# A change to a kernel

A Trainium2 kernel in Tile. Each change is traced through the code before it is run; then its result is given, and at the end why.

## The inputs

From the reference program:

~~~python
D_MODEL = 1024
BATCH = 1
SEQ = 512
DEPTH = 1
N_HEADS = 8
HEAD_DIM = 64
V_DIM = 2 * HEAD_DIM
QK_WIDTH = N_HEADS * 2 * HEAD_DIM
ATTN_WIDTH = N_HEADS * V_DIM
LRU_WIDTH = D_MODEL
LRU_BLOCKS = 8
LRU_BLOCK = LRU_WIDTH // LRU_BLOCKS
CONV_WIDTH = 4
LRU_C = 8.0
D_FF = 4 * D_MODEL
N_BUCKETS = 32
MAX_DISTANCE = 128
Q_BLOCK = 128
EPS = 1e-6
IN_WIDTH = 3 * QK_WIDTH // 2 * 0 + QK_WIDTH + QK_WIDTH + ATTN_WIDTH + 2 * LRU_WIDTH + 2 * D_MODEL
kernel_name = 'hybrid_diffattn_rglru_gated_block'
_drawn_inputs = setup_inputs
def setup_inputs(seed: int = 0) -> dict:
    key = jax.random.key(seed)
    ks = jax.random.split(key, 24)
    f32 = jnp.float32
    nrm = lambda k, shape, scale: jax.random.normal(k, shape, f32) * scale
    gain = lambda k, shape: 1.0 + 0.05 * jax.random.normal(k, shape, f32)
    x = jax.random.normal(ks[0], (BATCH, SEQ, D_MODEL), f32)
    u = jax.random.uniform(ks[15], (DEPTH, LRU_WIDTH), f32, minval=0.9, maxval=0.999)
    a0 = u ** (1.0 / LRU_C)
    lru_lambda = jnp.log(a0) - jnp.log1p(-a0)
    return {
        'x': x,
        'norm_mix_g': gain(ks[1], (DEPTH, D_MODEL)),
        'w_in': nrm(ks[2], (DEPTH, D_MODEL, IN_WIDTH), D_MODEL ** -0.5),
        'q_norm_g': gain(ks[3], (DEPTH, HEAD_DIM)),
        'k_norm_g': gain(ks[4], (DEPTH, HEAD_DIM)),
        'lambda_q1': nrm(ks[5], (DEPTH, HEAD_DIM), 0.1),
        'lambda_k1': nrm(ks[6], (DEPTH, HEAD_DIM), 0.1),
        'lambda_q2': nrm(ks[7], (DEPTH, HEAD_DIM), 0.1),
        'lambda_k2': nrm(ks[8], (DEPTH, HEAD_DIM), 0.1),
        'subln_g': gain(ks[9], (DEPTH, V_DIM)),
        'conv_w': nrm(ks[10], (DEPTH, CONV_WIDTH, LRU_WIDTH), CONV_WIDTH ** -0.5),
        'conv_b': nrm(ks[11], (DEPTH, LRU_WIDTH), 0.02),
        'w_rg_a': nrm(ks[12], (DEPTH, LRU_BLOCKS, LRU_BLOCK, LRU_BLOCK), LRU_BLOCK ** -0.5),
        'b_rg_a': nrm(ks[13], (DEPTH, LRU_BLOCKS, LRU_BLOCK), 0.02),
        'w_rg_x': nrm(ks[14], (DEPTH, LRU_BLOCKS, LRU_BLOCK, LRU_BLOCK), LRU_BLOCK ** -0.5),
        'b_rg_x': nrm(ks[16], (DEPTH, LRU_BLOCKS, LRU_BLOCK), 0.02),
        'lru_lambda': lru_lambda,
        'w_proj_attn': nrm(ks[17], (DEPTH, ATTN_WIDTH, D_MODEL), ATTN_WIDTH ** -0.5),
        'w_proj_rnn': nrm(ks[18], (DEPTH, LRU_WIDTH, D_MODEL), LRU_WIDTH ** -0.5),
        'w_out': nrm(ks[19], (DEPTH, D_MODEL, D_MODEL), D_MODEL ** -0.5),
        'norm_mlp_g': gain(ks[20], (DEPTH, D_MODEL)),
        'w_up': nrm(ks[21], (DEPTH, D_MODEL, D_FF), D_MODEL ** -0.5),
        'w_down': nrm(ks[22], (DEPTH, D_FF, D_MODEL), D_FF ** -0.5),
        'rel_bias': nrm(ks[23], (N_BUCKETS, N_HEADS), 0.5),
    }
def setup_inputs(seed=0):
    import zlib
    import numpy as np
    out = dict(_drawn_inputs(seed))
    spreads = {}
    factors = {'k_norm_g': 2.701, 'lambda_q1': 64.0, 'lambda_k2': 3.396, 'b_rg_a': 64.0, 'b_rg_x': 39.255}
    for name, (base, spread) in spreads.items():
        noise = np.random.default_rng([zlib.crc32(name.encode()), seed]).standard_normal(out[name].shape)
        drawn = base * np.exp(spread * noise) if base else spread * noise
        out[name] = __import__('jax').numpy.asarray(drawn.astype(out[name].dtype))
    for name, factor in factors.items():
        out[name] = (out[name] * factor).astype(out[name].dtype)
    return out
~~~

## The kernel

This version passes the check below. Parts that the changes do not touch are left out, as marked.

~~~python
import math
from contextlib import ExitStack
import numpy as np
import concourse.bass as bass
import concourse.tile as tile
from concourse import mybir
from concourse.masks import make_identity
from concourse._compat import with_exitstack
F32 = mybir.dt.float32
F32R = mybir.dt.float32r
I32 = mybir.dt.int32
AF = mybir.ActivationFunctionType
ALU = mybir.AluOpType
AX = mybir.AxisListType
ORDER = mybir.DependencyInfo(mybir.DependencyClass.NoSync, mybir.DependencyReason.DATA)
P = 128
S = 512
DM = 1024
NT = S // P
KT = DM // P
NH = 8
DFF = 4096
EPS = 1e-6
LAMBDA_INIT = 0.8 - 0.6 * math.exp(0.0)
NBUCKET = 32
TW = 640
MASKED = -1e30
C_CW, C_CB, C_BA, C_BX, C_LM, C_QG, C_KG, C_SG, C_G1, C_G2 = 0, 32, 40, 48, 56, 64, 65, 66, 67, 75
NSM = 83
@with_exitstack
def tile_block(ctx: ExitStack, tc: tile.TileContext, x, w_in, w_rga, w_rgx, w_pa, w_pr, w_o,
               w_up, w_dn, rel_bias, smalls, lamv, onehot, out):
    nc = tc.nc
    cp = ctx.enter_context(tc.tile_pool(name="cp", bufs=1))
    dp = ctx.enter_context(tc.tile_pool(name="dp", bufs=1, space=bass.MemoryType.DRAM))
    wp = ctx.enter_context(tc.tile_pool(name="wp", bufs=3))
    hp = ctx.enter_context(tc.tile_pool(name="hp", bufs=1))
    sm = ctx.enter_context(tc.tile_pool(name="sm", bufs=4))
    es_ps = ExitStack()
    def psum_pool(name):
        es_ps.close()
        return es_ps.enter_context(tc.tile_pool(name=name, bufs=1, space=bass.MemoryType.PSUM, reuse_waits="tile"))
# ... lines 43 to 45 left out
    class InOrder:
        def __init__(self, engine):
            self.engine = engine
        def __getattr__(self, op):
            f = getattr(self.engine, op)
            def go(*a, **k):
                ins = f(*a, **k)
                i = ins.ins if hasattr(ins, "ins") else ins
                if self.engine in last:
                    tc.add_manual_dep(i, last[self.engine], ORDER, reason="order")
                last[self.engine] = i.name
                return ins
            return go
    V, A, G, T = InOrder(nc.vector), InOrder(nc.scalar), InOrder(nc.gpsimd), nc.tensor
    def psum(tag):
        return pp.tile([P, 512], F32, tag=tag, name=tag, bufs=nb[tag])
    slots = [4]
    class Weights:
        def __init__(self, ahead, raws):
            self.reqs, self.raw, self.units = [], [], []
            self.pos, self.done, self.ahead, self.raws = 0, 0, ahead, raws
        def cols(self, w, c0, k0=0, n=KT):
            for k0 in range(k0, k0 + n, 4):
                self.reqs.append((w[k0 * P:(k0 + 4) * P, c0:c0 + 256], 4))
            return self
        def fetch(self):
            while len(self.raw) < min(len(self.reqs), len(self.units) + self.raws):
                src, a = self.reqs[len(self.raw)]
                raw = wp.tile([P, a, 1024 // a], F32, tag="wraw", name="wraw", bufs=2)
                nc.sync.dma_start(raw, src.rearrange("(k p) c -> p k c", p=P))
                self.raw.append(raw)
        def cast(self, pool=None):
            assert pool or slots[0] > 0
            slots[0] -= 0 if pool else 1
            self.fetch()
            n = len(self.units)
            raw, a = self.raw[n], self.reqs[n][1]
            hi, lo = ((pool or wp).tile([P, a, 1024 // a], F32R, tag=t, name=t, bufs=2 if pool else 4) for t in ("whi", "wlo"))
            A.copy(hi, raw)
            V.tensor_tensor(out=lo, in0=raw, in1=hi.bitcast(F32), op=ALU.subtract)
            self.raw[n] = None
            self.units.append((hi, lo))
            self.fetch()
        def pump(self):
            if slots[0] > 0 and len(self.units) < min(len(self.reqs), self.pos + self.ahead):
                self.cast()
        def get(self):
            if len(self.units) == self.pos:
                self.cast()
            self.pos += 1
            return self.units[self.pos - 1]
        def free(self):
            slots[0] += 1
    def mm3(o, l, r, first, last):
        T.matmul(o, l[0], r[0], start=first, stop=False)
        T.matmul(o, l[0], r[1], start=False, stop=False)
        T.matmul(o, l[1], r[0], start=False, stop=last)
    def split(hi, lo, src, scale=None):
        if scale is None:
            A.copy(hi, src)
            V.tensor_tensor(out=lo, in0=src, in1=hi.bitcast(F32), op=ALU.subtract)
        else:
            A.activation(hi, src, AF.Copy, scale=scale)
            V.scalar_tensor_tensor(out=lo, in0=src, scalar=scale, in1=hi.bitcast(F32), op0=ALU.mult, op1=ALU.subtract)
    def cols_proj(ws, acts, done, by_col=False, nu=2):
        kn = 4 * nu
        going.append(1)
        if by_col:
            us, ps = [ws.get() for _ in range(nu)], []
            for c in range(2):
                cs = slice(c * P, (c + 1) * P)
                ps.append(psum("acc"))
                for k in range(kn):
                    hi, lo = us[k // 4]
                    mm3(ps[c], (hi[:, k % 4, cs], lo[:, k % 4, cs]), acts(k), k == 0, k == kn - 1)
                    if k % 4 == 3:
                        if c == 1:
                            ws.free()
                        else:
                            ws.pump()
                        if c + k == kn:
                            done(ps)
                            going.pop()
                        yield 2.6
            return
        ps = [psum("acc"), psum("acc")]
        for u in range(nu):
            hi, lo = ws.get()
            for k in range(4):
                kk = 4 * u + k
                r = acts(kk)
                for c in range(2):
                    cs = slice(c * P, (c + 1) * P)
                    mm3(ps[c], (hi[:, k, cs], lo[:, k, cs]), r, kk == 0, kk == kn - 1)
                if k == 3:
                    ws.free()
                if kk == kn - 1:
                    done(ps)
                    going.pop()
                ws.pump()
                yield 1.3
    def run(g):
        for _ in g:
            pass
    owed, going = [0.0], []
    def fill_in(filler, amount):
        owed[0] += amount
        while owed[0] > 0:
            got = next(filler, None)
            if got is None:
                owed[0] = 0.0
                break
            owed[0] -= got
    def chain(*gs):
        for g in gs:
            yield from g
    ident = cp.tile([P, P], F32, name="ident")
    make_identity(nc, ident)
    ones = cp.tile([P, 1], F32, name="ones")
    G.memset(ones, 1.0)
    warm = cp.tile([P, 1], F32, name="warm")
    A.activation(warm, ones, AF.Tanh)
    mhalf = cp.tile([P, 16], F32, name="mhalf")
    G.memset(mhalf, -0.5)
    def rstd_of(dst, ss, n, width):
        t = sm.tile([P, width], F32, tag="ms", name="ms")
        V.tensor_scalar(out=t, in0=ss, scalar1=1.0 / n, scalar2=EPS, op0=ALU.mult, op1=ALU.add)
        G.tensor_tensor(out=dst, in0=t, in1=mhalf[:, :width], op=ALU.pow)
    hT = [hp.tile([P, KT, S], F32R, tag=f"hT{j}", name=f"hT{j}") for j in range(2)]
    smt = cp.tile([P, NSM], F32, name="smt")
    def h_act(k):
        return hT[0][:, k, :], hT[1][:, k, :]
    def h_tok(k, t):
        ts = slice(t * P, (t + 1) * P)
        return hT[0][:, k, ts], hT[1][:, k, ts]
    def tok_proj(bank, ws, t):
        b = bank[:, 256 * (t % 2):256 * (t % 2) + 256]
        for k in range(KT):
            w = ws[k // 4]
            mm3(b, h_tok(k, t), (w[0][:, k % 4, :], w[1][:, k % 4, :]), k == 0, k == KT - 1)
            if t == NT - 1 and k % 4 == 3:
                wa.free()
        wa.pump()
    OQ, OK_, OV, OX, OG, OGA, OGR = (j * DM for j in range(7))
# ... lines 190 to 209 left out
    actp = es_act.enter_context(tc.tile_pool(name="actp", bufs=16, side="right", reuse_waits="tile"))
    def unit(name, dt=F32R):
        return actp.tile([P, 2, S], dt, tag="unit", name=name)
    def gate_out(dst, j, ps, rb=None):
        u = unit("gate", F32)
        for c in range(2):
            src = ps[c]
            if rb is not None:
                src = u[:, c, :]
                V.tensor_tensor(out=src, in0=ps[c], in1=rb, op=ALU.mult)
            A.activation(u[:, c, :], src, AF.Tanh, scale=0.5)
            dst[2 * j + c] = u[:, c, :]
    with tc.tile_pool(name="p1", bufs=1) as p1:
        on = p1.tile([P, P], F32, name="on")
        G.memset(on, 1.0)
        zero = p1.tile([P, 256], F32R, name="zero")
# ... lines 226 to 229 left out
        ssq = p1.tile([P, S], F32, name="ssq")
        xT = p1.tile([P, KT, S], F32, name="xT")
        hu = [p1.tile([P, KT, S], F32R, name=f"hu{z}", tag=f"hu{z}") for z in range(2)]
        raws = [[(wp if u else p1).tile([P, 4, 256], F32, name="wraw", tag="wraw", bufs=2) for u in range(2)] for z in range(2)]
# ... lines 234 to 242 left out
        ws = [[[wp.tile([P, 4, 256], F32R, tag=t, name=t, bufs=4) for t in ("whi", "wlo")] for u in range(2)] for z in range(2)]
        ps = [[psum("at"), psum("at")] for z in range(2)]
        for k0, k1 in pieces:
            u, kk = k0 // 4, slice(k0 % 4, (k1 - 1) % 4 + 1)
            for k in range(k0, k1):
                split(hu[0][:, k, :], hu[1][:, k, :], xT[:, k, :], smt[:, C_G1 + k:C_G1 + k + 1])
                if k == k0:
                    for z in range(2):
                        split(ws[z][u][0][:, kk, :], ws[z][u][1][:, kk, :], raws[z][u][:, kk, :])
            for k in range(k0, k1):
                sq = ssq if k == 0 else p1.tile([P, S], F32, tag="sq", name="sq", bufs=2)
# ... lines 254 to 256 left out
        def two(k):
            for z in range(2):
                for c in range(2):
                    w = ws[z][k // 4]
                    cs = slice(c * P, (c + 1) * P)
                    mm3(ps[z][c], (w[0][:, k % 4, cs], w[1][:, k % 4, cs]), (hu[0][:, k, :], hu[1][:, k, :]), k == 0, k == KT - 1)
        for k in range(5):
            two(k)
        slots[0] = 2
        wa.cast()
        pr = psum("at")
        for t in range(NT):
            T.matmul(pr[:, t:t + 1], ssq[:, t * P:(t + 1) * P], ones, start=True, stop=True)
        rs = sm.tile([P, NT], F32, tag="rs4", name="rs4")
        rstd_of(rs, pr[:, :NT], DM, NT)
        dg = p1.tile([P, S], F32, name="dg", tag="sq", bufs=2)
        for t in range(NT):
            A.activation(dg[:, t * P:(t + 1) * P], ident, AF.Copy, scale=rs[:, t:t + 1])
        two(5)
        wa.cast()
        rb = p1.tile([P, S], F32, name="rb")
        gu = cols_proj(wa, lambda k: (hu[0][:, k, :], hu[1][:, k, :]), lambda ps: gate_out(tga, 2, ps, rb))
        pb = psum("acc")
        T.matmul(pb, on, dg, start=True, stop=True)
# ... lines 281 to 284 left out
        for k in range(KT + 1):
            if k < KT:
                (G if k % 3 == 1 else V).tensor_tensor(out=xT[:, k, :], in0=xT[:, k, :], in1=rb, op=ALU.mult)
            if k > 0:
                split(hT[0][:, k - 1, :], hT[1][:, k - 1, :], xT[:, k - 1, :], smt[:, C_G1 + k - 1:C_G1 + k])
                next(gu)
        wa.pump()
        for z in range(2):
            gate_out(tga, z, ps[z], rb)
    qg = cp.tile([P, 1], F32, name="qg")
    V.tensor_scalar(out=qg, in0=smt[:, C_QG:C_QG + 1], scalar1=0.125, scalar2=None, op0=ALU.mult)
    kg = smt[:, C_KG:C_KG + 1]
    sg = cp.tile([P, 1], F32, name="sg")
    V.tensor_scalar(out=sg, in0=smt[:, C_SG:C_SG + 1], scalar1=1.0 - LAMBDA_INIT, scalar2=None, op0=ALU.mult)
    hb = cp.tile([P, 16], F32, name="hb")
    V.tensor_scalar(out=hb, in0=smt[:, C_BA:C_BA + 16], scalar1=0.5, scalar2=None, op0=ALU.mult)
    lneg = cp.tile([P, 1], F32, name="lneg")
    sp = cp.tile([P, 2, KT], F32, name="sp")
    tdram = dp.tile([NH, TW], F32, name="tdram")
    trep = [dp.tile([1, P * TW], F32, name=f"trep{h}", tag=f"trep{h}") for h in range(NH)]
    rdram = dp.tile([NH, S], F32, name="rdram")
    es_at = ExitStack()
    wk = es_at.enter_context(tc.tile_pool(name="wk", bufs=1, reuse_waits="tile"))
    toep = [wk.tile([P, S], F32, tag=f"toep{h}", name=f"toep{h}") for h in range(NH)]
    PT = []
    for half in range(2):
        PT.append([wk.tile([P, 2 + 2 * half, 256], F32R, name=f"pt{half}{z}", tag=f"pt{half}{z}") for z in range(2)])
        for z in range(2):
            G.memset(PT[half][z][:, 1 + 2 * half, 0:P].bitcast(F32), 0.0)
    def work(name):
        return wk.tile([P, S], F32, tag="pe", name=name, bufs=5)
    def bias_table():
        parts = ((0, 512), (512, 128))
        ohs = []
        for c0, n in parts:
            o = work("oh")
            nc.sync.dma_start(o[:64, :n], onehot[:, c0:c0 + n])
            ohs.append(o)
        rb = sm.tile([64, 32], F32, name="rbt", tag="rbt", bufs=1)
        G.memset(rb, 0.0)
# ... lines 325 to 340 left out
    def lam_diff(lt):
        lv = lt[:, :256].rearrange("p (a b c) -> p a b c", a=2, b=2)
        pv = lt[:, 256:384].rearrange("p (a c) -> p a c", a=2)
        V.tensor_tensor(out=pv, in0=lv[:, :, 0, :], in1=lv[:, :, 1, :], op=ALU.mult)
        t2 = lambda n: sm.tile([P, 2], F32, name=n, tag=n, bufs=1)
        ls, le = t2("ls"), t2("le")
        V.tensor_reduce(out=ls, in_=pv, axis=AX.X, op=ALU.add)
        A.activation(le, ls, AF.Exp)
        V.scalar_tensor_tensor(out=lneg, in0=le[:, 1:2], scalar=-LAMBDA_INIT, in1=le[:, 0:1], op0=ALU.add, op1=ALU.subtract)
    def softplus():
        lam = smt[:, C_LM:C_LM + KT]
        t8 = lambda n: sm.tile([P, KT], F32, name=n, tag=n, bufs=1)
        ab, e, den, s, s2, po, tmp, mx = (t8(n) for n in ("ab", "e", "den", "s", "s2", "po", "tmp", "mxl"))
        V.tensor_scalar(out=mx, in0=lam, scalar1=-1.0, scalar2=0.0, op0=ALU.mult, op1=ALU.max)
        V.memset(po, 1.0 / 17.0)
        A.activation(ab, lam, AF.Abs)
        A.activation(e, ab, AF.Exp, scale=-1.0)
        yield
        V.tensor_scalar(out=den, in0=e, scalar1=2.0, scalar2=None, op0=ALU.add)
# ... lines 360 to 362 left out
        V.tensor_tensor(out=s, in0=e, in1=tmp, op=ALU.mult)
        yield
        V.tensor_tensor(out=s2, in0=s, in1=s, op=ALU.mult)
        yield
        for j in range(7, -1, -1):
            V.tensor_tensor(out=tmp, in0=po, in1=s2, op=ALU.mult)
            yield
            V.tensor_scalar(out=po, in0=tmp, scalar1=1.0 / (2 * j + 1), scalar2=None, op0=ALU.add)
            yield
        V.tensor_tensor(out=tmp, in0=po, in1=s, op=ALU.mult)
        yield
        V.scalar_tensor_tensor(out=den, in0=tmp, scalar=2.0, in1=mx, op0=ALU.mult, op1=ALU.add)
        yield
        V.tensor_scalar(out=sp[:, 0, :], in0=den, scalar1=-4.0, scalar2=None, op0=ALU.mult)
        V.tensor_scalar(out=sp[:, 1, :], in0=den, scalar1=2.0, scalar2=None, op0=ALU.mult)
        yield
    def qkv_pair(j, qk, v):
        def proj(o, bank):
            ws = [wa.get(), wa.get()]
            for t in range(NT):
                if t % 2 == 0:
                    bank.append(psum("acc"))
                tok_proj(bank[t // 2], ws, t)
                yield 2.6
        def normed_a(b, qn):
            n = wk.tile([P, S], F32, tag="qn", name="qn", bufs=4)
            A.activation(n, b, AF.Square)
            ss = sm.tile([P, 8], F32, tag="ss8", name="ss8")
            V.tensor_reduce(out=ss, in_=n.rearrange("p (g d) -> p g d", g=8), axis=AX.X, op=ALU.add)
            rs = sm.tile([P, 8], F32, tag="rs8", name="rs8")
            rstd_of(rs, ss, 64, 8)
            qn.append(n)
            return b, n, rs
        def normed_b(b, n, rs):
            V.tensor_tensor(out=n.rearrange("p (g d) -> p g d", g=8), in0=b.rearrange("p (g d) -> p g d", g=8),
                            in1=rs.rearrange("p (g o) -> p g o", o=1).broadcast_to([P, 8, 64]), op=ALU.mult)
        def turn(qi, qn, gsc, hh):
            ps = psum("at")
            for t in range(NT):
                c0 = 256 * (t % 2) + P * hh
                T.transpose(out=ps[:, t * P:(t + 1) * P], in_=qn[t // 2][:, c0:c0 + P], identity=ident)
            d = unit("qkT")
            split(d[:, 0, :], d[:, 1, :], ps, gsc)
            qk[hh, qi] = d
        banks = {o: [] for o in (OQ, OK_, OV)}
        qn = {o: [] for o in (OQ, OK_)}
        pend, half = [], []
        for o, qi, gsc in ((OQ, 0, qg), (OK_, 1, kg), (OV, None, None)):
            for t, cost in enumerate(proj(o, banks[o])):
                half.append(None)
                ready = half.pop(0) if len(half) > 2 else None
                if ready:
                    normed_b(*ready)
                if t % 2 == 1:
                    b = banks[o][t // 2]
                    if o != OV:
                        half[-1] = normed_a(b, qn[o])
                    else:
                        vt = wk.tile([P, 2, 2, 256], F32R, tag="v", name="v", bufs=4)
                        split(vt[:, 0], vt[:, 1], b.rearrange("p (t c) -> p t c", t=2))
                        v.append(vt)
                if pend and t >= 2:
                    turn(*pend.pop(0))
                    cost += 0.45
                yield cost
                if j == 0 and o == OV and t == 0:
                    lam_diff(lt)
                if j == 0 and o != OQ:
                    next(bt)
            if o != OV:
                pend = [(qi, qn[o], gsc, 0), (qi, qn[o], gsc, 1)]
    def attention(fills, qks, vs, pads):
        st = {}
        def place(s):
            return s // NT, s % NT
        def logits(s):
            h, i = place(s)
            qk = qks[h // 2]
            qT, kT = qk[h % 2, 0], qk[h % 2, 1]
            N = max(256, P * (i + 1))
            lg = [psum("at"), psum("at")]
            for a, (x0, y0) in enumerate(((0, 0), (0, 1), (1, 0))):
                for c in range(2):
                    r = slice(64 * c, 64 * c + 64)
                    T.matmul(lg[c][:, :N], qT[r, x0, i * P:(i + 1) * P], kT[r, y0, :N], start=a == 0, stop=a == 2)
            st[s] = lg
        def soft_a(s):
# ... lines 450 to 452 left out
            mx = sm.tile([P, 2], F32, tag="mx", name="mx")
# ... lines 454 to 457 left out
            nm = sm.tile([P, 2], F32, tag="nm", name="nm")
            V.tensor_scalar(out=nm, in0=mx, scalar1=-1.0, scalar2=None, op0=ALU.mult)
            sums = sm.tile([P, 2], F32, tag="sums", name="sums")
            for c in range(2):
                A.activation(pe[c][:, :n], pe[c][:, :n], AF.Exp, bias=nm[:, c:c + 1], accum_out=sums[:, c:c + 1])
            st[s] = pe, sums
        def soft_b(s):
            n = P * (s % NT + 1)
            pe, sums = st[s]
            rc = sm.tile([P, 2], F32, tag="rc", name="rc")
            V.reciprocal(rc, sums)
            r2 = sm.tile([P, 1], F32, tag="r2", name="r2")
            V.tensor_scalar(out=r2, in0=rc[:, 1:2], scalar1=lneg, scalar2=None, op0=ALU.mult)
            V.tensor_scalar(out=pe[0][:, :n], in0=pe[0][:, :n], scalar1=rc[:, 0:1], scalar2=None, op0=ALU.mult)
            V.scalar_tensor_tensor(out=pe[0][:, :n], in0=pe[1][:, :n], scalar=r2, in1=pe[0][:, :n], op0=ALU.mult, op1=ALU.add)
            st[s] = pe[0]
        def turn(s):
            i = s % NT
            tp = psum("at")
            for b in range(i + 1):
                T.transpose(out=tp[:, b * P:(b + 1) * P], in_=st[s][:, b * P:(b + 1) * P], identity=ident)
            tv = tp[:, :P * (i + 1)].rearrange("p (b q) -> p b q", b=i + 1)
            half, qs = i // 2, slice((i % 2) * P, (i % 2) * P + P)
            pt = PT[half]
            split(pt[0][:, :i + 1, qs], pt[1][:, :i + 1, qs], tv)
        def av(s):
            h, i = place(s)
            half = i // 2
            pt = PT[half]
            if half == 0:
                st["av", h] = psum("at")
            o = st["av", h]
            for k in range(i + 1):
                vt = vs[h // 2][k // 2]
                hh = h % 2
                mm3(o[:, 256 * half:256 * half + 256], (vt[:, 0, k % 2, P * hh:P * hh + P], vt[:, 1, k % 2, P * hh:P * hh + P]),
                    (pt[0][:, k, :], pt[1][:, k, :]), k == 0, k == i)
        def post_a(h):
            o = st["av", h]
            of = wk.tile([P, S], F32, tag="of", name="of", bufs=2)
            sq = wk.tile([P, S], F32, tag="osq", name="osq")
            A.copy(of, o)
            A.activation(sq, o, AF.Square)
            st["of", h] = of, sq
        def post_b(h):
            of, sq = st["of", h]
            ps = psum("at")
            for t in range(NT):
                T.matmul(ps[:, t:t + 1], sq[:, t * P:(t + 1) * P], ones, start=True, stop=True)
            rs = sm.tile([P, NT], F32, tag="rs4", name="rs4")
            rstd_of(rs, ps[:, :NT], P, NT)
            G.dma_start(rdram[h, :].rearrange("(t p) -> p t", p=P), rs)
        def post_c(h):
            rb_ = wk.tile([P, S], F32, tag="osq", name="rb")
            G.dma_start(rb_, rdram[h:h + 1, :].broadcast_to([P, S]))
            st["rb", h] = rb_
        def post_d(h):
            of = st["of", h][0]
            V.tensor_tensor(out=of, in0=of, in1=st["rb", h], op=ALU.mult)
            aT[h] = unit("aT")
            split(aT[h][:, 0, :], aT[h][:, 1, :], of, sg)
        acts = {}
        def at(step, f, *a):
            acts.setdefault(step, []).append((f, a))
        for s in range(NH * NT):
            h, i = place(s)
# ... lines 524 to 535 left out
        for step in sorted(acts):
# ... lines 537 to 539 left out
            if step == 30:
                wa.ahead = wa.raws = 1
            if step == 36:
                wb.fetch()
            if step % (2 * NT) == 0 and j < NH // 2:
                run(fills[j])
                owed[0] = 0.0
            for f, a in sorted(acts[step], key=lambda z: order.index(z[0])):
                f(*a)
            next(bt, None)
            next(spg, None)
            fill_in(fills[min(j + 1, NH // 2)], pads[min(j, NH // 2)])
    def rnn_chunk(j, rp):
        def w2(name, dt=F32, bufs=2):
            return rp.tile([P, S], dt, tag=name, name=name, bufs=bufs)
        graw = rp.tile([P, 2, 2, P], F32, tag="graw", name="graw")
        for z, wsrc in enumerate((w_rga, w_rgx)):
            nc.sync.dma_start(graw[:, z], wsrc[2 * j:2 * j + 2].rearrange("n e f -> e n f"))
        gw = [rp.tile([P, 2, 2, P], F32R, tag=f"gw{z}", name=f"gw{z}") for z in range(2)]
        c1 = math.sqrt(2.0 / math.pi)
        d = [dict() for _ in range(2)]
        both = range(2)
        cw = lambda tap, c: smt[:, C_CW + 8 * tap + 2 * j + c:C_CW + 8 * tap + 2 * j + c + 1]
        def conv(px):
            def head():
                split(gw[0], gw[1], graw)
                for c in both:
                    t = 2 * j + c
                    d[c]["xc"] = w2("xc")
                    A.activation(d[c]["xc"], px[c], AF.Identity, scale=cw(3, c), bias=smt[:, C_CB + t:C_CB + t + 1])
            def tap(n):
                sh = 3 - n
                for c in both:
                    xc = d[c]["xc"]
                    V.scalar_tensor_tensor(out=xc[:, sh:], in0=px[c][:, :S - sh], scalar=cw(n, c), in1=xc[:, sh:], op0=ALU.mult, op1=ALU.add)
            def tail():
                for c in both:
                    d[c]["x2"] = w2("xh", F32R), w2("xl", F32R)
                    split(*d[c]["x2"], d[c]["xc"])
            return [head] + [lambda n=n: tap(n) for n in range(3)] + [tail]
        def gelu(pg):
            def a():
                for c in both:
                    d[c]["q"] = w2("q")
                    A.activation(d[c]["q"], pg[c], AF.Square)
                for c in both:
                    V.tensor_scalar(out=d[c]["q"], in0=d[c]["q"], scalar1=0.044715 * c1, scalar2=c1, op0=ALU.mult, op1=ALU.add)
            def b():
                for c in both:
                    V.tensor_tensor(out=d[c]["q"], in0=pg[c], in1=d[c]["q"], op=ALU.mult)
                for c in both:
                    A.activation(d[c]["q"], d[c]["q"], AF.Tanh)
            def e():
                for c in both:
                    V.scalar_tensor_tensor(out=d[c]["q"], in0=d[c]["q"], scalar=1.0, in1=pg[c], op0=ALU.add, op1=ALU.mult)
            return [a, b, e]
        def gates():
            for c in both:
                t = 2 * j + c
                th = []
                for z in range(2):
# ... lines 601 to 603 left out
                    A.activation(tt, ps, AF.Tanh, scale=0.5, bias=hb[:, 8 * z + t:8 * z + t + 1])
                    th.append(tt)
                d[c]["th"] = th
                ae = d[c]["ae"] = w2("ae")
                A.activation(ae, th[0], AF.Exp, scale=sp[:, 0, t:t + 1], bias=sp[:, 0, t:t + 1])
                A.activation(th[0], th[0], AF.Tanh, scale=sp[:, 1, t:t + 1], bias=sp[:, 1, t:t + 1])
        def lru():
            def a():
                for c in both:
                    w, ae = d[c]["th"][0], d[c]["ae"]
                    V.scalar_tensor_tensor(out=w, in0=ae, scalar=1.0, in1=w, op0=ALU.add, op1=ALU.mult)
            def b():
                for c in both:
                    w, ae = d[c]["th"][0], d[c]["ae"]
                    V.scalar_tensor_tensor(out=ae, in0=w, scalar=2.0, in1=w, op0=ALU.subtract, op1=ALU.mult)
                for c in both:
                    A.activation(d[c]["ae"], d[c]["ae"], AF.Sqrt, scale=-0.25)
            def e():
                for c in both:
                    V.scalar_tensor_tensor(out=d[c]["th"][1], in0=d[c]["th"][1], scalar=1.0, in1=d[c]["xc"], op0=ALU.add, op1=ALU.mult)
            def f():
                for c in both:
                    w = d[c]["th"][0]
                    A.activation(w, w, AF.Identity, scale=-1.0, bias=ones)
            def g():
                for c in both:
                    V.tensor_tensor(out=d[c]["th"][1], in0=d[c]["th"][1], in1=d[c]["ae"], op=ALU.mult)
            def h():
                for c in both:
                    V.tensor_tensor_scan(out=d[c]["ae"], data0=d[c]["th"][0], data1=d[c]["th"][1], initial=0.0, op0=ALU.mult, op1=ALU.add)
            def i():
                for c in both:
                    V.scalar_tensor_tensor(out=d[c]["q"], in0=d[c]["q"], scalar=0.5, in1=d[c]["ae"], op0=ALU.mult, op1=ALU.mult)
            def k():
                for c in both:
                    t = 2 * j + c
                    R[t] = rp.tile([P, 2, S], F32R, tag="R", name="R", bufs=8)
                    split(R[t][:, 0, :], R[t][:, 1, :], d[c]["q"])
            return [e, a, b, f, g, h, i, k]
        return conv, gelu, gates, lru
    def gate(dst, js):
        for j in js:
            yield from cols_proj(wa, h_act, lambda ps: gate_out(dst, j, ps), nb["at"] == 5)
    def y_attn():
        for j in range(4):
            def done(ps, j=j):
                for c in range(2):
                    d = tga[2 * j + c]
                    V.scalar_tensor_tensor(out=d, in0=d, scalar=1.0, in1=ps[c], op0=ALU.add, op1=ALU.mult)
            yield from cols_proj(wa, lambda k: (aT[k][:, 0, :], aT[k][:, 1, :]), done)
    def y_rnn(mh):
        for j in range(4):
            def done(ps, j=j):
                for c in range(2):
                    t = 2 * j + c
                    m = tgr[t]
                    V.scalar_tensor_tensor(out=m, in0=m, scalar=1.0, in1=ps[c], op0=ALU.add, op1=ALU.mult)
                    V.tensor_tensor(out=m, in0=m, in1=tga[t], op=ALU.add)
                    mT[t] = mh[0][:, t, :], mh[1][:, t, :]
                    split(mT[t][0], mT[t][1], m, 0.5)
            yield from cols_proj(wb, lambda k: (R[k][:, 0, :], R[k][:, 1, :]), done)
    ga = chain(gate(tga, [3]), gate(tgr, range(4)))
    bt = bias_table()
    next(bt)
    lt = work("lt")
    nc.sync.dma_start(lt[:, :256].rearrange("p (a b c) -> p a b c", a=2, b=2),
# ... lines 670 to 672 left out
    attention([qkv_pair(j, qks[j], vs[j]) for j in range(4)] + [ga], qks, vs, [3.6] * 4 + [2.8])
    while going:
        next(ga)
    wb.pump()
    es_at.close()
    pp = psum_pool("ppb")
    nb = {"acc": 6, "at": 2}
    with tc.tile_pool(name="rp", bufs=1, reuse_waits="tile") as rp:
# ... lines 681 to 683 left out
        def tick(cost):
            fill_in(fill, cost * 0.35)
            spare[0] += 1
            while side and spare[0] > 0:
                spare[0] -= 1
                side.pop(0)()
            spare[0] = min(spare[0], 1)
        keep = []
        pend = None
        for j in range(4):
            conv, gelu, gates, lru = rnn_chunk(j, rp)
            for n, cost in enumerate(cols_proj(wb, h_act, keep.append)):
                if pend and n == 2:
                    pend[0]()
                    side.extend(pend[1]())
                    pend = None
                tick(cost)
            side[:0] = conv(keep.pop())
            for cost in cols_proj(wb, h_act, keep.append):
                tick(cost)
            side.extend(gelu(keep.pop()))
            pend = gates, lru
        tick(2.6)
        pend[0]()
        side.extend(pend[1]())
        wa.ahead = 2
        while side:
            tick(4.0)
        run(fill)
        wb.ahead, wb.raws = 3, 2
        mh = [hp.tile([P, KT, S], F32R, tag=f"hT{j}", name=f"mT{j}") for j in range(2)]
        run(y_rnn(mh))
    es_act.close()
    pp = psum_pool("ppc")
    nb = {"acc": 8}
    fin = ctx.enter_context(tc.tile_pool(name="fin", bufs=1, reuse_waits="tile"))
    x2 = fin.tile([P, KT, S], F32, name="x2")
    for k in range(0, KT, 2):
        nc.sync.dma_start(x2[:, k:k + 2, :], x[k * P:(k + 2) * P, :].rearrange("(k p) s -> p k s", p=P))
    onesr = fin.tile([P, P], F32R, name="onesr")
    r2 = fin.tile([P, S], F32, name="r2")
    scratch = fin.tile([P, 6, S], F32, tag="us", name="scratch", bufs=2)
    G.memset(scratch[:, 0, :P], 1.0)
    V.tensor_copy(onesr, scratch[:, 0, :P])
    ssq = scratch[:, 1, :]
    def form_tile(name):
        return fin.tile([P, 4, 256], F32, tag="fa", name=name, bufs=2)
    def split_raw(fa, dst):
        split(dst[:, 0, 0:3], dst[:, 1, 0:3], fa[:, 0:3])
    def sums(fa):
        fs = fin.tile([P, 4, 256], F32, tag="fs", name="fs")
        G.tensor_tensor(out=fs[:, 0], in0=fa[:, 3], in1=fa[:, 2], op=ALU.subtract)
        G.tensor_tensor(out=fs[:, 1], in0=fs[:, 0], in1=fa[:, 0], op=ALU.subtract)
        G.tensor_tensor(out=fs[:, 2], in0=fa[:, 0], in1=fa[:, 3], op=ALU.subtract)
        G.tensor_tensor(out=fs[:, 3], in0=fa[:, 1], in1=fs[:, 1], op=ALU.add)
        return fs
    def split_sums(fs, dst):
        split(dst[:, 0, 3:7], dst[:, 1, 3:7], fs)
    h2s = [fin.tile([P, 2, 7, 256], F32R, tag=f"h2s{j}", name=f"h2s{j}") for j in range(4)]
    owing = []
    def merged(j):
        def done(ps):
            fa = form_tile("h2f")
            for c in range(2):
                t = 2 * j + c
                V.tensor_tensor(out=x2[:, t, :], in0=ps[c], in1=x2[:, t, :], op=ALU.add)
                dst = fa[:, 0:4:3, :] if c == 0 else fa[:, 1:3, :]
                A.activation(dst, x2[:, t, :].rearrange("p (h s) -> p h s", h=2), AF.Copy, scale=smt[:, C_G2 + t:C_G2 + t + 1])
            split_raw(fa, h2s[j])
            fs = sums(fa)
            owing.append(lambda: split_sums(fs, h2s[j]))
            for c in range(2):
                t = 2 * j + c
                sq = ssq if t == 0 else scratch[:, 2 + t % 2, :]
                A.activation(sq, x2[:, t, :], AF.Square)
                if t:
                    G.tensor_tensor(out=ssq, in0=ssq, in1=sq, op=ALU.add)
        return cols_proj(wb, lambda k: mT[k], done)
    PRODUCTS = {"M1": 0, "M2": 1, "M4": 2, "M5": 3, "M6": 4, "M7": 5, "M3": 6}
    TAIL = ("M6", "M5", "M7", "M3", "M4")
    units, steps = [], []
    for ch in range(4):
        for kind in ("up", "down"):
            u0 = len(units)
            for m in range(4):
                units.append((kind, ch, m))
            full, most, rest = range(4), range(3), range(3, 4)
            rows = []
            if kind == "down" or ch == 0:
                rows += [(u0, p, most) for p in ("M1", "M2", "M5")] + [(u0 + 1, p, most) for p in ("M1", "M2")]
                rows += [(u0, p, rest) for p in ("M1", "M2")] + [(u0 + 1, p, rest) for p in ("M1", "M2")]
                rows += [(u0, p, rest if p == "M5" else full) for p in TAIL] + [(u0 + 1, p, full) for p in TAIL]
            else:
                rows += [(u, p, full) for u in (u0, u0 + 1) for p in ("M1", "M2") + TAIL]
            rows += [(u, p, full) for u in (u0 + 2, u0 + 3) for p in ("M1", "M2") + TAIL]
            steps += rows
    ops = list(dict.fromkeys((u, p) for u, p, _ in steps))
    raw, tsum, cast_of, finished, banks, acts = {}, {}, {}, set(), {}, {}
    n_cast, n_load, n_add = [0], [0], [0]
    OPS = 8
    def blocks(v):
        kind, ch, m = units[v]
        w = w_up[:, 1024 * ch + 256 * m:1024 * ch + 256 * m + 256] if kind == "up" else w_dn[1024 * ch:1024 * ch + 1024, 256 * m:256 * m + 256]
        w = w.rearrange("(k two p) (h c) -> two h p k c", two=2, p=P, h=2)
        return w[0, 0], w[0, 1], w[1, 0], w[1, 1]
    def load(v):
        b11, _, b21, b22 = blocks(v)
        t = [fin.tile([P, 4, P], F32, tag="rb", name=n, bufs=6) for n in ("b11", "b21", "b22")]
        ts = wp.tile([P, 2, 4, P], F32, tag="wraw", name="t13", bufs=2)
        nc.sync.dma_start(ts[:, 0], b11)
        nc.sync.dma_start(ts[:, 1], b22)
        for d, s in zip(t, (b11, b21, b22)):
            nc.sync.dma_start(d, s)
        raw[v] = t + [ts]
    def add(v):
        b12 = blocks(v)[1]
        for z in range(2):
            G.dma_start(raw[v][3][:, z], b12, accum_op=ALU.add)
    def cast(n):
        v, p = ops[n]
        b11, b21, b22, ts = raw[v]
        if p == "M6":
            t = tsum[v] = fin.tile([P, 2, 4, P], F32, tag="t24", name="t24")
            V.tensor_tensor(out=t[:, 0], in0=ts[:, 0], in1=b22, op=ALU.add)
            V.tensor_tensor(out=t[:, 1], in0=t[:, 0], in1=b21, op=ALU.add)
        src = {"M1": b11, "M2": b21, "M3": b22, "M5": ts[:, 0], "M7": ts[:, 1]}.get(p)
        if src is None:
            src = tsum[v][:, 0 if p == "M6" else 1]
        o = wp.tile([P, 2, 4, P], F32R, tag=("whi", "wlo")[n % 2], name="op", bufs=4)
        split(o[:, 0], o[:, 1], src)
        cast_of[v, p] = o
    def pump(limit, most=2):
        while n_load[0] < len(units) and (len(wb.units) + 1 - len(wb.reqs) >= n_load[0] or len(wb.units) == len(wb.reqs)) and (
                n_load[0] < 2 or all((n_load[0] - 2, p) in cast_of for p in PRODUCTS)):
            load(n_load[0])
            n_load[0] += 1
        for _ in range(most):
            n = n_cast[0]
            if n >= len(ops) or n >= limit or (n >= OPS and ops[n - OPS] not in finished):
                return
            v, p = ops[n]
            while n_add[0] <= v or (n_add[0] == v + 1 < n_load[0] and p == "M5") or (n_add[0] < 2 == n_load[0]):
                add(n_add[0])
                n_add[0] += 1
            cast(n)
            n_cast[0] += 1
    clk, due = [0.0], []
    def later(us, f):
        due.append((clk[0] + us, f))
    def tick(us):
        clk[0] += us
        for d in sorted(due, key=lambda d: d[0]):
            if d[0] <= clk[0]:
                due.remove(d)
                d[1]()
    def up_out(v, p, X, Y, Z):
        ch, m = units[v][1:]
        if p == "M1":
            acts[v] = form_tile("uf")
        fa = acts[v]
        if p == "M1":
            A.copy(fa[:, 0], Y)
        elif p == "M2":
            V.tensor_tensor(out=fa[:, 0], in0=X, in1=fa[:, 0], op=ALU.add)
        elif p == "M6":
            A.copy(fa[:, 1], Y)
        elif p == "M5":
            A.copy(fa[:, 2], Z)
        elif p == "M7":
            V.tensor_tensor(out=fa[:, 2], in0=fa[:, 2], in1=Y, op=ALU.subtract)
        elif p == "M3":
            V.tensor_tensor(out=fa[:, 1], in0=Z, in1=fa[:, 1], op=ALU.subtract)
            A.activation(fa[:, 0:3], fa[:, 0:3], AF.Relu)
            G.tensor_tensor(out=fa[:, 0:3], in0=fa[:, 0:3], in1=fa[:, 0:3], op=ALU.mult)
        elif p == "M4":
            A.activation(fa[:, 3], Y, AF.Relu)
            G.tensor_tensor(out=fa[:, 3], in0=fa[:, 3], in1=fa[:, 3], op=ALU.mult)
            u = hp.tile([P, 2, 7, 256], F32R, tag=f"hT{m}", name=f"us{m}") if m < 2 else fin.tile([P, 2, 7, 256], F32R, tag="us", name=f"us{m}", bufs=2)
            us[m] = u
            fs = sums(fa)
            later(2.0 if m == 3 else 4.0, lambda: split_raw(fa, u))
            later(4.3 if m == 3 else 8.0, lambda: split_sums(fs, u))
    us = [None] * 4
    def down_out(v, p, X, Y, Z):
        ch, m = units[v][1:]
        for q, ps, c, h, op in (("M1", Y, 0, 0, ALU.add), ("M2", X, 0, 0, ALU.add), ("M6", Y, 1, 0, None), ("M5", Z, 1, 1, ALU.add),
                                ("M7", Y, 1, 1, None), ("M3", Z, 1, 0, ALU.add), ("M4", Y, 0, 1, ALU.add)):
            if q == p:
                o = x2[:, 2 * m + c, 256 * h:256 * h + 256]
                if op is None:
                    V.tensor_tensor(out=o, in0=o, in1=ps, op=ALU.subtract)
                else:
                    V.tensor_tensor(out=o, in0=ps, in1=o, op=op)
        if ch == 3:
            for q, c, h in (("M2", 0, 0), ("M7", 1, 1), ("M3", 1, 0), ("M4", 0, 1)):
                if q == p:
                    s = slice(256 * h, 256 * h + 256)
                    o = x2[:, 2 * m + c, s]
                    V.tensor_tensor(out=o, in0=o, in1=r2[:, s], op=ALU.mult)
                    nc.sync.dma_start(out[(2 * m + c) * P:(2 * m + c + 1) * P, s], o)
    def norm2():
        s2 = [fin.tile([P, 4, 256], F32R, tag="fa", name="s2", bufs=2) for _ in range(1)][0]
        hi, lo = s2[:, 0:2].rearrange("p a b -> p (a b)"), s2[:, 2:4].rearrange("p a b -> p (a b)")
        split(hi, lo, ssq)
        ps = psum("acc")
        T.matmul(ps, onesr, hi, start=True, stop=False)
        T.matmul(ps, onesr, lo, start=False, stop=True)
        m = scratch[:, 4, :]
        V.tensor_scalar(out=m, in0=ps, scalar1=1.0 / DM, scalar2=EPS, op0=ALU.mult, op1=ALU.add)
        later(2.0, lambda: V.reciprocal(r2, m))
        for t in range(KT):
            later(4.0 + 1.5 * t, lambda t=t: V.tensor_tensor(out=x2[:, t, :], in0=x2[:, t, :], in1=m, op=ALU.mult))
    for j in range(4):
        for n, _ in enumerate(merged(j)):
            if n == 0 and owing:
                owing.pop(0)()
            pump(2 * slots[0] if len(wb.units) == len(wb.reqs) else 0)
    pump(8, 3)
    owing.pop(0)()
    seen = {}
    for s, (v, p, pairs) in enumerate(steps):
        kind, ch, m = units[v]
        if v not in banks:
            banks[v] = [psum("acc")[:, :256] for _ in range(3)]
        X, Y, Z = banks[v]
        b = {"M2": X, "M5": Z, "M3": Z}.get(p, Y)
        src = h2s if kind == "up" else us
        while (v, p) not in cast_of:
            pump(len(ops), 1)
        o = cast_of[v, p]
        f = PRODUCTS[p]
        for i in pairs:
            a = src[i]
            k = seen[v, p] = seen.get((v, p), 0) + 1
            first = k == 1 and p in ("M1", "M2", "M5")
            for n, (l, r) in enumerate(((0, 0), (0, 1), (1, 0))):
                T.matmul(b, o[:, l, i], a[:, r, f], start=first and n == 0, stop=k == 4 and n == 2, skip_group_check=True)
        tick(0.36 * len(pairs))
        if seen[v, p] == 4:
            finished.add((v, p))
            (up_out if kind == "up" else down_out)(v, p, X, Y, Z)
        if s == 16:
            norm2()
        pump(len(ops))
    es_ps.close()
def _onehot():
    d = 511 - np.arange(TW)
    n = np.maximum(d, 0)
    nf = np.maximum(n, 1).astype(np.float32)
    large = 16 + (np.log(nf / np.float32(16)) / np.float32(math.log(8.0)) * np.float32(16)).astype(np.int32)
    b = np.where(n < 16, n, np.minimum(large, NBUCKET - 1))
    oh = np.zeros((64, TW), np.float32)
    for y in range(TW):
        oh[b[y] if d[y] >= 0 else NBUCKET, y] = 1.0
    return oh
def kernel(**inputs):
    import concourse.bacc as _bacc
    from concourse.bass_utils import run_bass_kernel_spmd as _run
    g = {k: np.asarray(v) for k, v in inputs.items()}
    pt = lambda a: a.reshape(-1, KT, P).transpose(2, 0, 1).reshape(P, -1)
    smalls = np.concatenate([
        pt(g["conv_w"][0]), pt(g["conv_b"]), pt(g["b_rg_a"].reshape(1, DM)), pt(g["b_rg_x"].reshape(1, DM)), pt(g["lru_lambda"]),
        np.tile(g["q_norm_g"][0], 2).reshape(P, 1), np.tile(g["k_norm_g"][0], 2).reshape(P, 1), g["subln_g"][0].reshape(P, 1), pt(g["norm_mix_g"]), pt(g["norm_mlp_g"])], axis=1)
# ... lines 947 to 952 left out
    for name, a in ins.items():
        a = np.ascontiguousarray(a)
        arrays[f"in_{name}_dram"] = a
        args.append(nc.dram_tensor(f"in_{name}_dram", a.shape, mybir.dt.from_np(a.dtype), kind="ExternalInput").ap())
    args.append(nc.dram_tensor("out_0_dram", (DM, S), F32, kind="ExternalOutput").ap())
# ... lines 958 to 962 left out
~~~

## The check

Each version is built for the chip and then run in the instruction-level simulator with its race detector on. The run must end, and the outputs must be finite and agree with the reference within bounds. A version can fail by a data race, a semaphore race, a deadlock, NaN or inf, wrong values, a read of memory that it has not written, or a refusal by the build. The simulator fills memory that was never written with NaN and refuses most reads of bytes that still belong to an earlier tile. Tile gives a tile its slot at its first write; tiles of one tag take their slots in the order in which the code first writes them, while other ready work may be reordered; a deadlock over slots is found when the kernel is built. The race detector takes semaphore waits and drains, with what follows from them, as order. Queue order serves between TensorE's matmuls and transposes, except in the row-tile case below; on another engine it does not order a compute instruction's write after an earlier compute instruction's read, whatever the distance. It also counts as data races, when nothing orders them, two engines on one PSUM bank and 32-partition quadrant, reads included; two matmuls from different row tiles of one tiling mode into one bank and quadrant; and two Pool instructions in which different Q7 cores both read or both write the same 16 partitions, the cores being counted from each operand's start partition. A wait on an engine's compute instruction covers its earlier compute instructions. Most reads of SBUF or PSUM bytes last written under another tensor's name are refused, padding included.

## Change 1, to the kernel above

~~~diff
--- before.py
+++ after.py
@@ -730,12 +730,12 @@
         return fin.tile([P, 4, 256], F32, tag="fa", name=name, bufs=2)
     def split_raw(fa, dst):
         split(dst[:, 0, 0:3], dst[:, 1, 0:3], fa[:, 0:3])
-    def sums(fa):
+    def sums(fa, E):
         fs = fin.tile([P, 4, 256], F32, tag="fs", name="fs")
-        G.tensor_tensor(out=fs[:, 0], in0=fa[:, 3], in1=fa[:, 2], op=ALU.subtract)
-        G.tensor_tensor(out=fs[:, 1], in0=fs[:, 0], in1=fa[:, 0], op=ALU.subtract)
-        G.tensor_tensor(out=fs[:, 2], in0=fa[:, 0], in1=fa[:, 3], op=ALU.subtract)
-        G.tensor_tensor(out=fs[:, 3], in0=fa[:, 1], in1=fs[:, 1], op=ALU.add)
+        E.tensor_tensor(out=fs[:, 0], in0=fa[:, 3], in1=fa[:, 2], op=ALU.subtract)
+        E.tensor_tensor(out=fs[:, 1], in0=fs[:, 0], in1=fa[:, 0], op=ALU.subtract)
+        E.tensor_tensor(out=fs[:, 2], in0=fa[:, 0], in1=fa[:, 3], op=ALU.subtract)
+        E.tensor_tensor(out=fs[:, 3], in0=fa[:, 1], in1=fs[:, 1], op=ALU.add)
         return fs
     def split_sums(fs, dst):
         split(dst[:, 0, 3:7], dst[:, 1, 3:7], fs)
@@ -750,7 +750,7 @@
                 dst = fa[:, 0:4:3, :] if c == 0 else fa[:, 1:3, :]
                 A.activation(dst, x2[:, t, :].rearrange("p (h s) -> p h s", h=2), AF.Copy, scale=smt[:, C_G2 + t:C_G2 + t + 1])
             split_raw(fa, h2s[j])
-            fs = sums(fa)
+            fs = sums(fa, V if j == 3 else G)
             owing.append(lambda: split_sums(fs, h2s[j]))
             for c in range(2):
                 t = 2 * j + c
@@ -799,19 +799,27 @@
         b12 = blocks(v)[1]
         for z in range(2):
             G.dma_start(raw[v][3][:, z], b12, accum_op=ALU.add)
-    def cast(n):
+    half = []
+    def cast_lo():
+        while half:
+            key, o, src = half.pop(0)
+            V.tensor_tensor(out=o[:, 1], in0=src, in1=o[:, 0].bitcast(F32), op=ALU.subtract)
+            cast_of[key] = o
+    def cast_hi(n):
         v, p = ops[n]
         b11, b21, b22, ts = raw[v]
-        if p == "M6":
-            t = tsum[v] = fin.tile([P, 2, 4, P], F32, tag="t24", name="t24")
-            V.tensor_tensor(out=t[:, 0], in0=ts[:, 0], in1=b22, op=ALU.add)
-            V.tensor_tensor(out=t[:, 1], in0=t[:, 0], in1=b21, op=ALU.add)
+        ahead = next((u for u, q in ops[n:n + 3] if q == "M6" and u not in tsum), None)
+        if ahead is not None and all(ops.index((u, "M4")) < n for u in tsum):
+            a11, a21, a22, as_ = raw[ahead]
+            t = tsum[ahead] = fin.tile([P, 2, 4, P], F32, tag="t24", name="t24")
+            V.tensor_tensor(out=t[:, 0], in0=as_[:, 0], in1=a22, op=ALU.add)
+            V.tensor_tensor(out=t[:, 1], in0=t[:, 0], in1=a21, op=ALU.add)
         src = {"M1": b11, "M2": b21, "M3": b22, "M5": ts[:, 0], "M7": ts[:, 1]}.get(p)
         if src is None:
             src = tsum[v][:, 0 if p == "M6" else 1]
         o = wp.tile([P, 2, 4, P], F32R, tag=("whi", "wlo")[n % 2], name="op", bufs=4)
-        split(o[:, 0], o[:, 1], src)
-        cast_of[v, p] = o
+        A.copy(o[:, 0], src)
+        half.append(((v, p), o, src))
     def pump(limit, most=2):
         while n_load[0] < len(units) and (len(wb.units) + 1 - len(wb.reqs) >= n_load[0] or len(wb.units) == len(wb.reqs)) and (
                 n_load[0] < 2 or all((n_load[0] - 2, p) in cast_of for p in PRODUCTS)):
@@ -819,13 +827,14 @@
             n_load[0] += 1
         for _ in range(most):
             n = n_cast[0]
+            cast_lo()
             if n >= len(ops) or n >= limit or (n >= OPS and ops[n - OPS] not in finished):
                 return
             v, p = ops[n]
             while n_add[0] <= v or (n_add[0] == v + 1 < n_load[0] and p == "M5") or (n_add[0] < 2 == n_load[0]):
                 add(n_add[0])
                 n_add[0] += 1
-            cast(n)
+            cast_hi(n)
             n_cast[0] += 1
     clk, due = [0.0], []
     def later(us, f):
@@ -841,6 +850,7 @@
         if p == "M1":
             acts[v] = form_tile("uf")
         fa = acts[v]
+        E = V if m == 3 else G
         if p == "M1":
             A.copy(fa[:, 0], Y)
         elif p == "M2":
@@ -853,16 +863,22 @@
             V.tensor_tensor(out=fa[:, 2], in0=fa[:, 2], in1=Y, op=ALU.subtract)
         elif p == "M3":
             V.tensor_tensor(out=fa[:, 1], in0=Z, in1=fa[:, 1], op=ALU.subtract)
-            A.activation(fa[:, 0:3], fa[:, 0:3], AF.Relu)
-            G.tensor_tensor(out=fa[:, 0:3], in0=fa[:, 0:3], in1=fa[:, 0:3], op=ALU.mult)
+            later(0.5, lambda: relu2(fa[:, 0:3], fa[:, 0:3], E))
         elif p == "M4":
-            A.activation(fa[:, 3], Y, AF.Relu)
-            G.tensor_tensor(out=fa[:, 3], in0=fa[:, 3], in1=fa[:, 3], op=ALU.mult)
+            relu2(fa[:, 3], Y, E)
             u = hp.tile([P, 2, 7, 256], F32R, tag=f"hT{m}", name=f"us{m}") if m < 2 else fin.tile([P, 2, 7, 256], F32R, tag="us", name=f"us{m}", bufs=2)
             us[m] = u
-            fs = sums(fa)
-            later(2.0 if m == 3 else 4.0, lambda: split_raw(fa, u))
-            later(4.3 if m == 3 else 8.0, lambda: split_sums(fs, u))
+            got = []
+            later(0.5, lambda: got.append(sums(fa, E)))
+            split_later((1.0, 1.5) if m == 3 else (3.0, 4.5), lambda: fa[:, 0:3], u, 0)
+            split_later((2.0, 3.0) if m == 3 else (8.0, 9.5), lambda: got[0], u, 3)
+    def relu2(dst, src, E):
+        A.activation(dst, src, AF.Relu)
+        E.tensor_tensor(out=dst, in0=dst, in1=dst, op=ALU.mult)
+    def split_later(when, src, dst, f0):
+        f = slice(f0, 3 if f0 == 0 else 7)
+        later(when[0], lambda: A.copy(dst[:, 0, f], src()))
+        later(when[1], lambda: V.tensor_tensor(out=dst[:, 1, f], in0=src(), in1=dst[:, 0, f].bitcast(F32), op=ALU.subtract))
     us = [None] * 4
     def down_out(v, p, X, Y, Z):
         ch, m = units[v][1:]
@@ -882,8 +898,8 @@
                     V.tensor_tensor(out=o, in0=o, in1=r2[:, s], op=ALU.mult)
                     nc.sync.dma_start(out[(2 * m + c) * P:(2 * m + c + 1) * P, s], o)
     def norm2():
-        s2 = [fin.tile([P, 4, 256], F32R, tag="fa", name="s2", bufs=2) for _ in range(1)][0]
-        hi, lo = s2[:, 0:2].rearrange("p a b -> p (a b)"), s2[:, 2:4].rearrange("p a b -> p (a b)")
+        s2 = fin.tile([P, 2, S], F32R, tag="us", name="s2", bufs=2)
+        hi, lo = s2[:, 0], s2[:, 1]
         split(hi, lo, ssq)
         ps = psum("acc")
         T.matmul(ps, onesr, hi, start=True, stop=False)
~~~

### Trace

1. The hunks, in order.
- `sums(fa, E)`: four `tensor_tensor` calls on a chosen engine; tag `fs`, one slot.
- `merged`: `V if j == 3 else G`.
- `cast` becomes `cast_hi` (A copy) and `cast_lo` (V subtract, sets `cast_of`), joined by the list `half`; the `t24` sums (one slot) may come up to two ops early.
- `pump`: calls `cast_lo()` at the start of each trip.
- `up_out`: the relu of `fa[:, 0:3]` moves to `later(0.5)`, `sums` to `later(0.5)`, and hi and lo get separate delays.
- New helpers `relu2` and `split_later`.
- `norm2`: `s2` moves from tag `fa` to tag `us` (two slots), shape [P,2,512].

2. Names. `half` was a loop variable of the outer function. Its old uses inside `qkv_pair`, `turn` and `av` are local, and the `PT` loop has ended. `relu2` and `split_later` are defined before the main loop calls `up_out`. `fa`, `E`, `u` and `got` belong to each call, so the lambdas bind the right unit.

3. Op numbers for chunk 0. u0: M1=0, M2=1, M5=2; u1: M1=3, M2=4; u0: M6=5, M7=6, M3=7, M4=8; u1: M6=9, M5=10, M7=11, M3=12, M4=13; u2 is 14 to 20, u3 is 21 to 27, u4 starts at 28. Steps: u0's M4 is step 13, u1's M4 18, u2's M4 25, u3's M4 32; the down rows start at 33.

4. Can `while (v, p) not in cast_of: pump(len(ops), 1)` spin? With hi issued and lo pending, the next `pump` first runs `cast_lo()`, which sets the key even when the following test returns. The loop ends. With `most=2` and only one op castable, the second trip flushes it in the same call.

5. Early `t24`. At n=3, `ops[3:6]` holds u0's M6, so `tsum[0]` is made from `raw[0]`; `add(0)` ran before op 0. At n=7 and n=8 u1's M6 is in the window, but `ops.index((0,"M4"))` = 8 is not below n. At n=9 it is, and `cast_lo` has already issued op 8's lo, the last reader of the old sum. At n=14, u2's own M1, `add(2)` has been issued (cast of op 10, end of step 10) and op 13's lo flushed. n=21 is alike, with `add(3)` at op 17. At n=31 the window holds 33, so ahead is u4 while v=5: `raw[4]` is loaded and added, and u3's M4 is 27. u5 waits until n=37. Every M6 finds its key, and each new sum is written after the last reader of the old one.

6. Loads. `load(n)` tests `cast_of` before `cast_lo`, so it may slip one pump. Casts 12 and 13 come at step 11, lo 13 at step 12, `load(3)` at step 13. Op 17 is cast at step 14, so `add(3)` still finds `n_load` = 4. For chunk 0's down, op 41's lo is at step 45 and `load(7)` at 46, before op 49. No `raw[v]` is missing. The V queue waits at op 14 for `add(2)`; on G nothing ahead of that add depends on later V work.

7. Order of the relu. M3 registers `later(0.5)`; the next step is M4 with four pairs, and `tick(1.44)` runs before `up_out`. So `fa[:, 0:3]` is squared before `sums`, which comes at least one tick after M4. Closed by the call order in the main loop.

8. Is `us` written before the down rows read it? u2's M4 at clock T sets hi 3.0, lo 4.5, then 8.0 and 9.5. Step 32's tick is T+10.08, so all four are issued. u3's M4 at U sets 1.0, 1.5, 2.0, 3.0; steps 33 to 35 reach U+1.08, 2.16 and 3.24. These rows and steps 36 and 37 use blocks 0 to 2 only; block 3 is first read at step 38. No read precedes its write. Sorting by time keeps hi ahead of lo, and `got` filled before `got[0]`.

9. The one `fs` slot. From u0's M4 the clock goes 1.44, 1.80 (M5 rest, one pair), 3.24, 4.68, 6.12 at step 18. u1's `sums` is due at 6.62, issued at step 19 (7.56); u0's `fs` reads are due at 8.0 (step 20, clock 9.0) and 9.5 (step 21, 10.44). So G's new write is issued before the old tile's last reads. Does A or V need anything G does behind it? Between those ticks no `add` is issued: ops 22 and 23 belong to u3, whose add was at step 14, and `add(4)` comes with op 24 after step 21's tick. u1's raw hi at 9.12 reads `fa`, whose G squaring precedes `sums`. u2's first `A.copy` into `fa` needs u0's `fa` released; its raw lo was due at 4.5, issued at step 17. A and V reach the old reads, then G proceeds. No cycle.

10. Other `fs` turns. u2's M4 lies 10.08 after u1's, u3's 10.08 after u2's; the last reads are at 9.5. Later chunks have the same gap or more. In `merged(3)` V writes `fs` after `owing.pop` at n == 0 issued block 2's reads.

11. The `fa` tag. u1's raw lo, due 4.5 after step 18, is out by step 22; u3's `fa` is wanted at step 26. In later chunks a slot is wanted again at least seven steps after M4. Dropping `s2` there only removes a tenant.

12. The `us` tag. `scratch` holds one slot, `s2` the other at step 16: 4096 bytes against 14336 for a `us` tile, so no growth. `s2` is free after two matmuls. The last multiply with `m` is due 14.5 later, by step 27; u2's `us` is first written at step 28 and u3's at 33. Both slots can be had. `hi` and `lo` are [P,512] as the matmul needs, and both are written before it.

13. Engines. The moved arithmetic on V and G is SBUF only; `relu2(fa[:, 3], Y, E)` reads PSUM on A, as the Trainium skill's PSUM access table allows. V's chain `fs[:,0]`, then `fs[:,1]`, then `fs[:,3]` is a same-engine read after write; the Trainium skill's Vector page says DRAIN does not protect it. These are tile accesses, which get their semaphores automatically. A to V handovers in `split_later` and `cast_lo` are tile dependencies as well. The arithmetic is unchanged.

14. Weighing. No fault was found. The riskiest place is the `fs` write at step 19 ahead of reads issued at steps 20 and 21; it is closed because `add(4)` and every other G result that A or V needs lies outside that window. Next is the early `t24`, closed by the `ops.index((u, "M4")) < n` test. The forecast is a pass, with some remaining chance of a slot cycle.

Verdict before the run: it passes the check (chance of passing: 88 in 100).

### Result

The version passed the check. It also gave the right result on a Trainium2 chip.

## Why change 1 passed

A near version deadlocked:

~~~text
DeadlockException: Deadlock detected!
Tile t13_5593 (needed by I-5594, InstDMACopy from kernel.py::793) is waiting for a slot of tag 'wraw' of pool 'wp' (bufs=2); all of that tag's slots are held by t13_5302, t13_5359.
Tile b22_5592 (needed by I-5598, InstDMACopy from kernel.py::796) is waiting for a slot of tag 'rb' of pool 'fin' (bufs=6); all of that tag's slots are held by b11_5356, b11_5590, b21_5357, b21_5591, b22_5301, b22_5358.
Tile t24_5439 (needed by I-5440, InstTensorTensor from kernel.py::52) is waiting for a slot of tag 't24' (without tag= or offset=, a tile's tag is its name) of pool 'fin' (bufs=1); all of that tag's slots are held by t24_5387.
[cut]
~~~

From that version to this one:

~~~diff
--- before.py
+++ after.py
@@ -809,10 +809,13 @@
         v, p = ops[n]
         b11, b21, b22, ts = raw[v]
-        if p == "M1":
-            t = tsum[v] = fin.tile([P, 2, 4, P], F32, tag="t24", name="t24")
-            V.tensor_tensor(out=t[:, 0], in0=ts[:, 0], in1=b22, op=ALU.add)
-            V.tensor_tensor(out=t[:, 1], in0=t[:, 0], in1=b21, op=ALU.add)
-        t = tsum[v]
-        src = {"M1": b11, "M2": b21, "M3": b22, "M5": ts[:, 0], "M7": ts[:, 1], "M6": t[:, 0], "M4": t[:, 1]}[p]
+        ahead = next((u for u, q in ops[n:n + 3] if q == "M6" and u not in tsum), None)
+        if ahead is not None and all(ops.index((u, "M4")) < n for u in tsum):
+            a11, a21, a22, as_ = raw[ahead]
+            t = tsum[ahead] = fin.tile([P, 2, 4, P], F32, tag="t24", name="t24")
+            V.tensor_tensor(out=t[:, 0], in0=as_[:, 0], in1=a22, op=ALU.add)
+            V.tensor_tensor(out=t[:, 1], in0=t[:, 0], in1=a21, op=ALU.add)
+        src = {"M1": b11, "M2": b21, "M3": b22, "M5": ts[:, 0], "M7": ts[:, 1]}.get(p)
+        if src is None:
+            src = tsum[v][:, 0 if p == "M6" else 1]
         o = wp.tile([P, 2, 4, P], F32R, tag=("whi", "wlo")[n % 2], name="op", bufs=4)
         A.copy(o[:, 0], src)
@@ -896,6 +899,6 @@
                     nc.sync.dma_start(out[(2 * m + c) * P:(2 * m + c + 1) * P, s], o)
     def norm2():
-        s2 = [fin.tile([P, 4, 256], F32R, tag="fa", name="s2", bufs=2) for _ in range(1)][0]
-        hi, lo = s2[:, 0:2].rearrange("p a b -> p (a b)"), s2[:, 2:4].rearrange("p a b -> p (a b)")
+        s2 = fin.tile([P, 2, S], F32R, tag="us", name="s2", bufs=2)
+        hi, lo = s2[:, 0], s2[:, 1]
         split(hi, lo, ssq)
         ps = psum("acc")
~~~

The single `t24` slot is the tightest place. The casts run M1, M2, M5 of the first unit, then M1, M2 of the second, and only at op 5 the first unit's M6; its M4 is op 8.

The near version wrote the sums under `if p == "M1"`, so the second unit's were due at op 3. Its V write needs the first sums released, but their readers, ops 5 and 8, include V subtracts that `InOrder` queues behind that write. The message prints this shape: `t24_5439` waits for one slot held by `t24_5387`. That these are the second and first unit is likely. The `wraw` and `rb` waits are likely fallout.

Here `all(ops.index((u, "M4")) < n for u in tsum)` holds the second sums back until n=9, after `cast_lo` has issued op 8's subtract. The slot rule comes from the check and the message, the order from the code.

Moving `s2` closes another likely cycle, not run on its own. At step 16 the clock is 4.32 past u0's M4, while u0's low split of `fa` is due at 4.5. In tag `fa`, `s2` would need u0's slot, and V's split of `s2` would stand ahead of that release.

The trace in hindsight. The forecast was right. Step 5 decided it, by testing the `ops.index` guard at n=7, 8 and 9.

Step 9 is false: "1.44, 1.80 (M5 rest, one pair), 3.24, 4.68, 6.12 at step 18". The short M5 is u0's, at step 10; u1's has four pairs, so the clock is 1.44, 2.88, 4.32, 5.76, 7.20. Thus u1's `sums` is due at 7.70, not "6.62", and is issued at 8.64; u0's `fs` reads go at steps 19 and 20, not "(step 20, clock 9.0)" and "(step 21, 10.44)". The "raw hi at 9.12" is due at 10.20. Step 14 repeats "reads issued at steps 20 and 21". `add(4)` at step 21 still comes later, so no cycle follows.

The pass settles the slot doubts about `t24`, `fs` and `us`.

To carry over. When a sum in a one-slot tag is formed earlier in an interleaved cast list, check that every reader of the previous sum is already issued on the in-order engine that writes the new one. When reads of a tile are delayed, recount the clock at each later tenant of its tag.
